# A change to a kernel

A Trainium2 kernel in Tile for eight cores. Each change is traced through the code before it is run; then its result is given, and at the end why.

## The inputs

From the reference program:

~~~python
D_MODEL = 2048
BATCH = 1
SEQ = 256
DEPTH = 2
N_MIXERS = 2
N_ATTN_LAYERS = (DEPTH + 1) // 2
N_REC_LAYERS = DEPTH // 2
N_HEADS = 16
HEAD_DIM = D_MODEL // N_HEADS
MOBA_BLOCK = 256
MOBA_TOPK = 3
Q_CHUNK = 32
NUM_BUCKETS = 32
MAX_DISTANCE = 4096
D_RNN = D_MODEL
N_GATE_BLOCKS = 16
GATE_BLOCK = D_RNN // N_GATE_BLOCKS
CONV_WIDTH = 4
LRU_C = 8.0
D_FF = 4 * D_MODEL
EPS = 1e-6
kernel_name = "moba_rglru_interleaved_trunk"
_drawn_inputs = setup_float32
def setup_float32(seed: int = 0) -> dict:
    key = jax.random.key(0)
    ks = jax.random.split(key, 20)
    f32 = jnp.float32
    nrm = lambda k, shape, s: jax.random.normal(k, shape, f32) * s
    u = jax.random.uniform(ks[13], (N_REC_LAYERS, D_RNN), f32, 0.9, 0.999)
    a0 = u ** (1.0 / LRU_C)
    lam = jnp.log(a0) - jnp.log1p(-a0)
    return {
        "x": nrm(ks[0], (BATCH, SEQ, D_MODEL), 1.0),
        "rel_bias": nrm(ks[1], (NUM_BUCKETS, N_HEADS), 0.5),
        "mix_norm": 1.0 + nrm(ks[2], (DEPTH, D_MODEL), 0.02),
        "mlp_norm": 1.0 + nrm(ks[3], (DEPTH, D_MODEL), 0.02),
        "final_norm": 1.0 + nrm(ks[4], (D_MODEL,), 0.02),
        "attn_w_qkv": nrm(ks[5], (N_ATTN_LAYERS, D_MODEL, 3 * N_HEADS * HEAD_DIM), D_MODEL ** -0.5),
        "attn_w_o": nrm(ks[6], (N_ATTN_LAYERS, N_HEADS * HEAD_DIM, D_MODEL), D_MODEL ** -0.5),
        "rec_w_in": nrm(ks[7], (N_REC_LAYERS, D_MODEL, 2 * D_RNN), D_MODEL ** -0.5),
        "rec_conv_w": nrm(ks[8], (N_REC_LAYERS, CONV_WIDTH, D_RNN), CONV_WIDTH ** -0.5),
        "rec_conv_b": nrm(ks[9], (N_REC_LAYERS, D_RNN), 0.01),
        "rec_w_rg": nrm(ks[10], (N_REC_LAYERS, N_GATE_BLOCKS, GATE_BLOCK, GATE_BLOCK), GATE_BLOCK ** -0.5),
        "rec_b_rg": nrm(ks[11], (N_REC_LAYERS, D_RNN), 0.01),
        "rec_w_ig": nrm(ks[12], (N_REC_LAYERS, N_GATE_BLOCKS, GATE_BLOCK, GATE_BLOCK), GATE_BLOCK ** -0.5),
        "rec_b_ig": nrm(ks[14], (N_REC_LAYERS, D_RNN), 0.01),
        "rec_lambda": lam,
        "rec_w_out": nrm(ks[15], (N_REC_LAYERS, D_RNN, D_MODEL), D_RNN ** -0.5),
        "mlp_w1": nrm(ks[16], (DEPTH, D_MODEL, D_FF), D_MODEL ** -0.5),
        "mlp_w2": nrm(ks[17], (DEPTH, D_FF, D_MODEL), D_FF ** -0.5),
    }
def setup_float32(seed=0):
    import zlib
    import numpy as np
    out = dict(_drawn_inputs(seed))
    spreads = {}
    factors = {'mix_norm': 3.576,
     'final_norm': 23.732,
     'rec_conv_b': 19.404,
     'rec_b_rg': 169.377,
     'rec_b_ig': 31.142,
     'mlp_norm': 5.136}
    for name, (base, spread) in spreads.items():
        noise = np.random.default_rng([zlib.crc32(name.encode()), seed]).standard_normal(out[name].shape)
        drawn = base * np.exp(spread * noise) if base else spread * noise
        out[name] = __import__('jax').numpy.asarray(drawn.astype(out[name].dtype))
    for name, factor in factors.items():
        out[name] = (out[name] * factor).astype(out[name].dtype)
    return out
def setup_inputs():
    return {k: jnp.asarray(v).astype(jnp.bfloat16) for k, v in setup_float32(0).items()}
~~~

## The kernel

This version passes the check below.

~~~python
import math
import ml_dtypes
import numpy as np
import concourse.bass as bass
import concourse.tile as tile
from concourse import mybir
BF = mybir.dt.bfloat16
F32 = mybir.dt.float32
ALU = mybir.AluOpType
ACTF = mybir.ActivationFunctionType
AX = mybir.AxisListType
ET = mybir.EngineType
G = [list(range(8))]
ALL8 = ("core_a", "core_b", "hbm")
EPS = 1e-6
D = 2048
T = 128
SCALE = 128.0 ** -0.5
BUCKET_START = [0, 1, 2, 3, 4, 5, 6, 7, 8, 9, 10, 11, 12, 13, 14, 15, 16, 23, 32, 46, 64, 91, 128, 182, 256]
def input_shard_spec():
    return {
        "rel_bias": (None, ALL8),
        "mlp_norm": (None, ALL8),
        "final_norm": (ALL8,),
        "attn_w_o": (None, None, ALL8),
        "rec_conv_w": (None, None, ALL8),
        "rec_conv_b": (None, ALL8),
        "rec_w_rg": (None, ALL8, None, None),
        "rec_b_rg": (None, ALL8),
        "rec_w_ig": (None, ALL8, None, None),
        "rec_b_ig": (None, ALL8),
        "rec_lambda": (None, ALL8),
        "rec_w_out": (None, None, ALL8),
        "mlp_w1": (None, None, ALL8),
    }
def bucket_rows():
    e = np.zeros((33, 384), np.float32)
    for i in range(384):
        dist = 255 - i
        if dist >= 0:
            b = max(j for j in range(24) if BUCKET_START[j] <= dist)
            e[b, i] = 1.0
        else:
            e[32, i] = -1e30
    return e.astype(ml_dtypes.bfloat16)
def kernel(tc, ins, outs):
    nc = tc.nc
    from contextlib import ExitStack
    with ExitStack() as es:
        cst = es.enter_context(tc.tile_pool(name="cst", bufs=1))
        wp = es.enter_context(tc.tile_pool(name="wp", bufs=1))
        ap = es.enter_context(tc.tile_pool(name="ap", bufs=1))
        rp = es.enter_context(tc.tile_pool(name="rp", bufs=1))
        pp = es.enter_context(tc.tile_pool(name="pp", bufs=4, space=bass.MemoryType.PSUM))
        dp = es.enter_context(tc.tile_pool(name="dp", bufs=1, space=bass.MemoryType.DRAM))
        es.enter_context(tc.manual_schedule(engines={ET.PE, ET.SP, ET.DVE, ET.Activation, ET.Pool}))
        body(nc, tc, ins, outs, cst, wp, ap, rp, pp, dp)
def body(nc, tc, ins, outs, cst, wp, ap, rp, pp, dp):
    V, S, PE, P = nc.vector, nc.scalar, nc.tensor, nc.gpsimd
    def bank(dt=F32, n=512, tag="b"):
        return pp.tile([128, n], dt, tag=tag, bufs=4, name="bank_" + tag)
    def bc(a, shape, axis):
        return a.unsqueeze(axis).to_broadcast(shape)
    issued = []
    def after(i, name):
        tc.add_manual_dep(
            i.ins, name, mybir.DependencyInfo(mybir.DependencyClass.Sync, mybir.DependencyReason.DATA), reason="order"
        )
    def wdma(out, in_, window=4):
        i = nc.sync.dma_start(out, in_)
        if len(issued) >= window:
            after(i, issued[-window].ins.name)
        issued.append(i)
        return i
    todo = []
    gate_ins = {}
    def pump(n, gate=None):
        for f in todo[:n]:
            i = f()
            if gate is not None:
                after(i, gate.ins.name)
                gate = None
        del todo[:n]
    def later(out, in_, window=4):
        todo.append(lambda: wdma(out, in_, window))
    x = ins["x"]
    idt = cst.tile([128, 256], BF, name="idt")
    identc = nc.inline_tensor(np.concatenate([np.eye(128), np.eye(128)[::-1]], 1).astype(ml_dtypes.bfloat16), name="idents")
    pid = nc.sync.partition_id()
    vec = cst.tile([16, 128], BF, name="vec")
    vecb = cst.tile([16, 128], BF, name="vecb")
    xin = [rp.tile([128, D], BF, tag="k8", bufs=4, name="xin%d" % c) for c in range(2)]
    for h in range(2):
        S.dma_start(xin[0][:, h * 1024:(h + 1) * 1024], x[0, 0:T, h * 1024:(h + 1) * 1024])
        if h == 0:
            S.dma_start(idt[:], identc[:, :])
            S.dma_start(vec[0:16, :], ins["mix_norm"][0, :].rearrange("(b c) -> b c", c=128))
    ones_b = cst.tile([128, 128], BF, name="ones_b")
    V.memset(ones_b[:], 1.0)
    def warm(n):
        ps = bank()
        for _ in range(n):
            PE.matmul(ps[:, 0:128], ones_b[:], ones_b[:], start=True, stop=True)
    P.dma_start(vecb[0:4, :], ins["mlp_norm"].rearrange("l (b c) -> (l b) c", c=128))
    P.dma_start(vecb[4:12, :], ins["rec_conv_w"].rearrange("o j (b c) -> (o j b) c", c=128))
    P.dma_start(vecb[12:14, :], ins["rec_conv_b"].rearrange("o (b c) -> (o b) c", c=128))
    P.dma_start(vecb[14:16, :], ins["rec_lambda"].rearrange("o (b c) -> (o b) c", c=128))
    rel = cst.tile([33, 2], BF, name="rel")
    V.memset(rel[:], 1.0)
    S.dma_start(rel[0:32, :], ins["rel_bias"][:, :])
    erow = cst.tile([33, 384], BF, name="erow")
    econst = nc.inline_tensor(bucket_rows(), name="bucket_rows")
    S.dma_start(erow[:], econst[:, :])
    ident, anti = idt[:, 0:128], idt[:, 128:256]
    identf = cst.tile([128, 128], F32, name="identf")
    V.tensor_copy(identf[:], ident)
    ones_f = cst.tile([128, 128], F32, name="ones_f")
    V.memset(ones_f[:], 1.0)
    mhalf = cst.tile([128, 1], F32, name="mhalf")
    V.memset(mhalf[:], -0.5)
    tiny = cst.tile([128, 1], F32, name="tiny")
    V.memset(tiny[:], 1e-30)
    epsc = cst.tile([128, 1], F32, name="epsc")
    V.memset(epsc[:], EPS)
    bpad = cst.tile([128, 512], BF, name="bpad")
    V.memset(bpad[:], 0.0)
    P.dma_start(bpad[0:1, 0:256], ins["rec_b_rg"][:, :])
    P.dma_start(bpad[0:1, 256:512], ins["rec_b_ig"][:, :])
    gfin = cst.tile([128, 256], BF, name="gfin")
    wqkv = []
    src = ins["attn_w_qkv"][0].rearrange("(kb p) (t c) -> kb p t c", p=128, t=3)
    for k in range(16):
        if k == 4:
            wdma(xin[1][:], x[0, T:2 * T, :], window=7)
        if k % 2 == 0:
            t2 = wp.tile([128, 2, 768], BF, tag="wA%d" % (k // 2), name="wqkv%d" % k)
        t = t2[:, k % 2, :].rearrange("p (t c) -> p t c", t=3)
        gate_ins["wqkv%d" % k] = wdma(t, src[k][:, :, bass.ds(pid * 256, 256)], window=7)
        wqkv.append(t)
    xs = ap.tile([128, 2, 256], BF, name="xs")
    wdma(xs[:], x[0].rearrange("(c p) d -> p c d", p=128)[:, :, bass.ds(pid * 256, 256)])
    vec2 = cst.tile([2, 128], BF, name="vec2")
    nc.sync.dma_start(vec2[:], ins["mix_norm"][1, bass.ds(pid * 256, 256)].rearrange("(b c) -> b c", c=128))
    def load_sq(name, key, window=4, parts=1):
        r = []
        s = ins[key][0].rearrange("(kb p) c -> p kb c", p=128)
        for k in range(4):
            t = wp.tile([128, 4, 256], BF, tag="sq%d" % k, name="%s%d" % (name, k))
            for q in range(parts):
                n = 4 // parts
                later(t[:, q * n:q * n + n, :], s[:, 4 * k + q * n:4 * k + q * n + n, :], window)
            r += [t[:, j, :] for j in range(4)]
        return r
    def load_w1(l, window=4, parts=1):
        r = {}
        sv = ins["mlp_w1"][l].rearrange("(kb p) c -> p kb c", p=128)
        n = 2 // parts
        for h in range(2):
            for k in range(8):
                t = wp.tile([128, 2, 512], BF, tag="w1_%d_%d" % (h, k), name="w1_%d_%d_%d" % (l, h, k))
                for q in range(parts):
                    later(t[:, q * n:q * n + n, :], sv[:, 2 * k + q * n:2 * k + q * n + n, h * 512:(h + 1) * 512],
                          window)
                r[h, 2 * k], r[h, 2 * k + 1] = t[:, 0, :], t[:, 1, :]
        return r
    def load_w2_rows():
        r = {}
        for h in range(2):
            for k in range(8):
                t = wp.tile([128, 1024], BF, tag="w2_%d_%d" % (h, k), name="w2r_%d_%d" % (h, k))
                for q in range(2):
                    later(t[:, q * 512:(q + 1) * 512], ins["mlp_w2"][
                        0, bass.ds(pid * 1024 + k * 128, 128), h * 1024 + q * 512:h * 1024 + (q + 1) * 512], 8)
                r[k, h] = t
        return r
    def load_w2_cols():
        r = {}
        sv = ins["mlp_w2"][1].rearrange("(r h j p) c -> h r p j c", r=8, h=2, j=4, p=128)
        for h in range(2):
            for k in range(8):
                t = wp.tile([128, 4, 256], BF, tag="w2_%d_%d" % (h, k), name="w2c_%d_%d" % (h, k))
                for q in range(2):
                    later(t[:, 2 * q:2 * q + 2, :], sv[h, k][:, 2 * q:2 * q + 2, bass.ds(pid * 256, 256)], 4 + h)
                for j in range(4):
                    r[h, k, j] = t[:, j, :]
        return r
    def load_win():
        r = []
        s = ins["rec_w_in"][0].rearrange("(kb two p) (t c) -> kb t p two c", p=128, t=2, two=2)
        for k in range(8):
            t = wp.tile([128, 2, 768], BF, tag="wA%d" % k, name="win%d" % k)
            tv = t[:, :, 0:512].rearrange("p two (t c) -> p two t c", t=2)
            for h in range(2):
                later(tv[:, :, h, :], s[k, h][:, :, bass.ds(pid * 256, 256)], 6)
            r += [tv[:, 0], tv[:, 1]]
        return r
    wo = load_sq("wo", "attn_w_o")
    w1 = [load_w1(0), None]
    w2r = load_w2_rows()
    win = load_win()
    later(gfin[:], ins["final_norm"][:].partition_broadcast(128), 5)
    wgate = wp.tile([128, 4, 128], BF, name="wgate")
    later(wgate[:, 0:2, :], ins["rec_w_rg"][0].rearrange("n c d -> c n d"), 3)
    later(wgate[:, 2:4, :], ins["rec_w_ig"][0].rearrange("n c d -> c n d"), 3)
    wout = load_sq("wout", "rec_w_out", 5, 2)
    w1[1] = load_w1(1, 4, 2)
    w2c = load_w2_cols()
    pump(8)
    vt = cst.tile([128, 36], F32, name="vt")
    gx0, gl0, gl1, gm1 = vt[:, 0:16], vt[:, 16:18], vt[:, 18:20], vt[:, 32:34]
    convb, lam = vt[:, 28:30], vt[:, 30:32]
    def vec_cols(lo, hi, src):
        vp = bank(BF, 1024)
        n = hi - lo
        PE.transpose(vp[:, 0:n], src, ident[0:n, 0:n])
        V.tensor_copy(vt[:, lo:hi], vp[:, 0:n])
    rtok, xT = [], []
    ssx = [cst.tile([128, 1], F32, name="ssx%d" % c) for c in range(2)]
    def x_in(c):
        xt = rp.tile([128, 16, T], BF, tag="recv%d" % c, bufs=2, name="xT%d" % c)
        for h in range(2):
            tp = bank(BF, 1024)
            for j in range(8):
                b = h * 8 + j
                PE.transpose(tp[:, j * 128:(j + 1) * 128], xin[c][:, b * 128:(b + 1) * 128], ident)
            if c == 0 and h == 0:
                vec_cols(0, 16, vec[0:16, :])
            V.tensor_tensor(
                xt[:, h * 8:h * 8 + 8, :],
                tp[:].rearrange("p (j t) -> p j t", t=T),
                bc(gx0[:, h * 8:h * 8 + 8], [128, 8, T], 2),
                op=ALU.mult,
            )
        xT.append(xt)
        sq = rp.tile([128, D], BF, tag="k8", bufs=4, name="sqx")
        S.activation(sq[:], xin[c][:], ACTF.Square, accum_out=ssx[c][:])
    def stats_x(c):
        rt = ap.tile([128, 1], F32, name="rtok%d" % c)
        V.tensor_scalar(rt[:], ssx[c][:], 1.0 / D, EPS, op0=ALU.mult, op1=ALU.add)
        P.tensor_tensor(rt[:], rt[:], mhalf[:], op=ALU.pow)
        rtok.append(rt)
    warm(24)
    x_in(0)
    warm(8)
    def bcast_row(col, name):
        dg = rp.tile([128, 128], F32, tag="dg", bufs=2, name="dg")
        V.tensor_scalar(dg[:], identf[:], col, None, op0=ALU.mult)
        ps = bank()
        PE.matmul(ps[:, 0:T], ones_f[:], dg[:], start=True, stop=True)
        return ps[:, 0:T]
    btoe = cst.tile([128, 2, 256], BF, name="btoe")
    def relpos():
        bp = bank()
        PE.matmul(bp[0:2, 0:384], rel[:], erow[:], start=True, stop=True)
        brow = cst.tile([2, 384], BF, name="brow")
        V.tensor_copy(brow[:], bp[0:2, 0:384])
        bdram = dp.tile([2, 384], BF, name="bdram")
        P.dma_start(bdram[:], brow[:])
        return bdram
    def relpos_load(bdram):
        bsrc = bdram[:]
        i = P.dma_start(btoe[:], bass.AP(bsrc.tensor, bsrc.offset, [[1, 128], [384, 2], [1, 256]]))
        after(i, gate_ins["wqkv13"].ins.name)
    def lam_consts():
        V.tensor_scalar(la[:], lam, -1.0, None, op0=ALU.mult)
        V.tensor_tensor(la[:], la[:], lam, op=ALU.max)
        S.activation(e[:], la[:], ACTF.Exp, scale=-1.0)
        V.tensor_scalar(w[:], e[:], 1.0, None, op0=ALU.add)
        V.tensor_scalar(dd[:], w[:], -1.0, None, op0=ALU.add)
        V.tensor_scalar(m[:], dd[:], 0.0, None, op0=ALU.is_equal)
        S.activation(ln[:], w[:], ACTF.Ln)
        S.activation(junk[:], tiny[:], ACTF.Tanh)
        V.tensor_tensor(ln[:], ln[:], m[:], op=ALU.add)
        V.tensor_tensor(dd[:], dd[:], m[:], op=ALU.add)
        V.reciprocal(dd[:], dd[:])
        V.tensor_tensor(ln[:], ln[:], dd[:], op=ALU.mult)
        V.tensor_tensor(e[:], e[:], ln[:], op=ALU.mult)
        V.tensor_scalar(c4[:], lam, 0.0, None, op0=ALU.min)
        V.tensor_tensor(c4[:], c4[:], e[:], op=ALU.subtract)
        V.tensor_scalar(c4[:], c4[:], 4.0, None, op0=ALU.mult)
    junk = cst.tile([128, 1], F32, name="junk")
    la, e, w, dd, m, ln, c4 = [cst.tile([128, 2], F32, name="lam%d" % i) for i in range(7)]
    rr = []
    def make_rr(c):
        ps = bcast_row(rtok[c][:], "r")
        r2 = rp.tile([128, 2, T], F32, tag="rg%d" % c, bufs=1, name="rr%d" % c)
        S.activation(r2[:, 0, :], ps, ACTF.Copy, scale=SCALE)
        S.activation(r2[:, 1, :], ps, ACTF.Copy)
        rr.append(r2)
    qkp, vps, qk, vv = [None, None], [None, None], [None, None], [None, None]
    def qkv_step(k, c):
        if k == 0:
            qkp[c], vps[c] = bank(tag="a"), bank(tag="a")
        for n in range(4):
            PE.matmul(
                qkp[c][:, n * 128:(n + 1) * 128],
                wqkv[k][:, n // 2, (n % 2) * 128:(n % 2 + 1) * 128],
                xT[c][:, k, :],
                start=(k == 0 and n == 0), stop=(k == 15), skip_group_check=True,
            )
        PE.matmul(vps[c][:, 0:256], xT[c][:, k, :], wqkv[k][:, 2, :], start=(k == 0), stop=(k == 15))
    def qkv_out(c):
        t = ap.tile([128, 2, 2, T], BF, name="qk%d" % c)
        V.tensor_tensor(
            t[:], qkp[c][:].rearrange("p (a h t) -> p a h t", a=2, h=2),
            bc(rr[c][:], [128, 2, 2, T], 2), op=ALU.mult,
        )
        qk[c] = t
        t = ap.tile([128, 256], BF, name="v%d" % c)
        S.activation(t[:], vps[c][:, 0:256], ACTF.Copy, scale=rtok[c][:])
        vv[c] = t
    xr = ap.tile([128, 2, 3 + 2 * T], BF, name="xr")
    cdiag = cst.tile([128, 8, 128], BF, name="cdiag")
    for k in range(16):
        qkv_step(k, 0)
        if k == 0:
            bdram = relpos()
        if k == 1:
            stats_x(0)
        if k == 3:
            x_in(1)
        if k == 5:
            vec_cols(16, 32, vecb[:])
            V.memset(xr[:, :, 0:3], 0.0)
            stats_x(1)
            relpos_load(bdram)
        if k == 8:
            make_rr(0)
        if k in (11, 13):
            qkv_step((k - 11) // 2, 1)
    qkv_out(0)
    class Group:
        n, block = 0, None
    def open_group(tiles, sems):
        close_group()
        outs_ = []
        for t in tiles:
            outs_ += [t[:, 0], t[:, 1]] if len(t.shape) == 4 else [t[:]]
        Group.block = tc.collective(replica_groups=G, shared_outs=outs_, sems=sems, stream="g%d" % Group.n)
        Group.cc = Group.block.__enter__()
        Group.left = list(Group.cc.sems)
        Group.n += 1
    def close_group():
        if Group.block is not None:
            assert not Group.left
            Group.block.__exit__(None, None, None)
            Group.block = None
    def exchange(dst, src, rearrange=None, repeat="R p f -> S p R f"):
        cc, sem = Group.cc, Group.left.pop(0)
        kw = dict(rearrange=rearrange) if rearrange else dict(repeat=repeat)
        inc = cc.remote_dma_broadcast_einops(dst, src, remote_sem=sem, **kw)
        cc.wait_inc(sem, inc, acquire=[dst])
    def recv_tile(c, name):
        return rp.tile([128, 2, 8, T], BF, tag="recv%d" % c, bufs=2, name=name)
    EVEN_ODD = list(range(0, 16, 2)) + list(range(1, 16, 2))
    def ss_tile(c):
        return rp.tile([128, 8, 1], F32, tag="ssall%d" % c, bufs=2, name="ssall")
    def scores(c):
        kw = T * (c + 1)
        sp = bank()
        spv = sp[:].rearrange("p (h k) -> p h k", h=2)
        for h in range(2):
            PE.matmul(spv[:, h, 0:kw], anti, btoe[:, h, 256 - kw:256], start=(h == 0), stop=False, skip_group_check=True)
            for kc in range(c + 1):
                PE.matmul(spv[:, h, kc * T:(kc + 1) * T], qk[c][:, 0, h, :], qk[kc][:, 1, h, :],
                          start=False, stop=True, skip_group_check=True)
        nmax = rp.tile([128, 2], F32, tag="nmax", bufs=2, name="nmax")
        V.tensor_reduce(nmax[:], spv[:, :, 0:kw], axis=AX.X, op=ALU.max, negate=True)
        pt = rp.tile([128, 2, 256], BF, tag="p", bufs=2, name="p")
        sm = rp.tile([128, 2], F32, tag="sm", bufs=2, name="sm")
        for h in range(2):
            S.activation(pt[:, h, 0:kw], spv[:, h, 0:kw], ACTF.Exp, bias=nmax[:, h:h + 1], accum_out=sm[:, h:h + 1])
        rs = rp.tile([128, 2], F32, tag="rs", bufs=2, name="rs")
        V.reciprocal(rs[:], sm[:])
        for h in range(2):
            V.tensor_scalar(pt[:, h, 0:kw], pt[:, h, 0:kw], rs[:, h:h + 1], None, op0=ALU.mult)
        return pt
    def p_transpose(c, pt):
        ptp = bank(BF, 1024)
        for h in range(2):
            for kc in range(c + 1):
                i = h * (c + 1) + kc
                PE.transpose(ptp[:, i * T:(i + 1) * T], pt[:, h, kc * T:(kc + 1) * T], ident)
        n = 2 * (c + 1) * T
        pT = rp.tile([128, 512], BF, tag="pT", bufs=1, name="pT")
        V.tensor_copy(pT[:, 0:n], ptp[:, 0:n])
        return pT
    def attend(c, pT, dst):
        for h in range(2):
            op = bank()
            for kc in range(c + 1):
                i = h * (c + 1) + kc
                PE.matmul(op[:, 0:T], vv[kc][:, h * 128:(h + 1) * 128], pT[:, i * T:(i + 1) * T],
                          start=(kc == 0), stop=(kc == c))
            o = rp.tile([128, T], BF, tag="o", bufs=4, name="o")
            gate_ins["o%d" % c] = S.copy(o[:], op[:, 0:T])
            exchange(dst[:, h], o[:])
    for k in range(2, 4):
        qkv_step(k, 1)
    pA = scores(0)
    for k in range(4, 9):
        qkv_step(k, 1)
    pA = p_transpose(0, pA)
    for k in range(9, 10):
        qkv_step(k, 1)
    oT = [recv_tile(c, "oT%d" % c) for c in range(2)]
    x1 = [recv_tile(0, "x1_0"), None]
    open_group([oT[0], x1[0], oT[1]], 6)
    attend(0, pA, oT[0])
    make_rr(1)
    for k in range(10, 16):
        qkv_step(k, 1)
    qkv_out(1)
    pump(3, gate_ins["o0"])
    res = []
    xsp = bank(BF, 1024)
    for c in range(2):
        for j in range(2):
            PE.transpose(xsp[:, (c * 2 + j) * T:(c * 2 + j + 1) * T], xs[:, c, j * 128:(j + 1) * 128], ident)
    for c in range(2):
        t = ap.tile([128, 2, T], F32, name="res%d" % c)
        V.tensor_copy(t[:].rearrange("p j t -> p (j t)"), xsp[:, c * 256:(c + 1) * 256])
        res.append(t)
    vec_cols(32, 34, vec2[:])
    def prep(c, g):
        rg = rp.tile([128, 2, T], F32, tag="rg%d" % c, bufs=1, name="rg")
        V.tensor_tensor(rg[:], res[c][:], bc(g, [128, 2, T], 2), op=ALU.mult)
        return rg
    def publish_half(c, src, g, rg, dst, j):
        mine = rp.tile([128, T], BF, tag="mine%d" % c, bufs=4, name="mine")
        i = V.scalar_tensor_tensor(mine[:], src, g[:, j:j + 1], rg[:, j, :], op0=ALU.mult, op1=ALU.add)
        exchange(dst[:, j], mine[:])
        return i
    def publish(c, srcs, g, rg, dst, name):
        for j in range(2):
            gate_ins[name] = publish_half(c, srcs[j], g, rg, dst, j)
    def settle(c, srcs):
        new = ap.tile([128, 2, T], F32, tag="resn%d" % c, bufs=2, name="resn")
        for j in range(2):
            V.tensor_tensor(new[:, j, :], srcs[j], res[c][:, j, :], op=ALU.add)
        sq = rp.tile([128, 256], BF, tag="sq%d" % c, bufs=2, name="sq")
        S.activation(sq[:], new[:].rearrange("p j t -> p (j t)"), ACTF.Square)
        res[c] = new
        return sq
    def publish_ss(c, sq, ssall):
        sp = bank()
        for j in range(2):
            PE.matmul(sp[:, 0:1], sq[:, j * T:(j + 1) * T], ones_b[:, 0:1], start=(j == 0), stop=(j == 1))
        ssm = rp.tile([128, 1], F32, tag="ssm%d" % c, bufs=2, name="ssm")
        V.tensor_copy(ssm[:], sp[:, 0:1])
        exchange(ssall[:], ssm[:])
    def stat(ssall, c, power):
        t = rp.tile([128, 1], F32, tag="st%d" % c, bufs=2, name="st")
        V.tensor_reduce(t[:], ssall[:].rearrange("p r f -> p (r f)"), axis=AX.X, op=ALU.add)
        V.tensor_scalar(t[:], t[:], 1.0 / D, EPS, op0=ALU.mult, op1=ALU.add)
        if power == -1.0:
            V.reciprocal(t[:], t[:])
        else:
            P.tensor_tensor(t[:], t[:], mhalf[:], op=ALU.pow)
        return t
    def diag(t):
        dg = rp.tile([128, 128], F32, tag="dg", bufs=2, name="dg")
        V.tensor_scalar(dg[:], identf[:], t[:], None, op0=ALU.mult)
        return dg
    def row(dg, c):
        ps = bank()
        PE.matmul(ps[:, 0:T], ones_f[:], dg[:], start=True, stop=True)
        o = rp.tile([128, T], F32, tag="srow%d" % c, bufs=2, name="srow")
        S.copy(o[:], ps[:, 0:T])
        return o
    def proj_cols(w, act, j):
        ps = bank(tag="a")
        for n, k in enumerate(EVEN_ODD):
            PE.matmul(ps[:, 0:T], w[k][:, j * 128:(j + 1) * 128], act[:, k % 2, k // 2, :],
                      start=(n == 0), stop=(n == 15))
        return ps[:, 0:T]
    def proj(w, act, between=None):
        ps = [bank(tag="a"), bank(tag="a")]
        for par in range(2):
            for j in range(2):
                for k in range(par, 16, 2):
                    PE.matmul(ps[j][:, 0:T], w[k][:, j * 128:(j + 1) * 128],
                              act[:, par, k // 2, :], start=(k == 0), stop=(k == 15))
            if par == 0 and between:
                between()
        return [p[:, 0:T] for p in ps]
    ss1, sq1 = [None, None], [None, None]
    pre = [prep(c, gl0) for c in range(2)]
    wps = []
    for j in range(2):
        wps.append(proj_cols(wo, oT[0], j))
        gate_ins["x1_0"] = publish_half(0, wps[j], gl0, pre[0], x1[0], j)
    sq1[0] = settle(0, wps)
    pB = scores(1)
    pump(5, gate_ins["x1_0"])
    pump(len(todo))
    def relu2(ps, dst, h):
        rl = rp.tile([128, 512], F32, tag="rl", bufs=1, name="rl")
        if h == 0:
            S.activation(rl[:], ps[:], ACTF.Relu)
            V.scalar_tensor_tensor(dst, ps[:], 0.0, rl[:], op0=ALU.max, op1=ALU.mult)
        else:
            V.tensor_scalar(rl[:], ps[:], 0.0, None, op0=ALU.max)
            S.activation(dst, rl[:], ACTF.Square)
    def w1_half(l, act, c, h, dst, hooks={}):
        ps = bank(tag="a")
        for n, k in enumerate(EVEN_ODD if h == 0 else range(16)):
            if n in hooks:
                hooks[n]()
            for f in range(4):
                PE.matmul(ps[:, f * T:(f + 1) * T], w1[l][h, k][:, f * 128:(f + 1) * 128],
                          act[:, k % 2, k // 2, :],
                          start=(n == 0 and f == 0), stop=(n == 15), skip_group_check=True)
        relu2(ps, dst, h)
    def w1_piece(c, h, hooks={}):
        piece = rp.tile([128, 512], BF, tag="hp", bufs=2, name="hp")
        w1_half(1, x3[c], c, h, piece[:], hooks)
        return piece
    def send_piece(c, h, piece):
        exchange(hg[c, h][:], piece[:])
    def w2_rows(hid, j, sh, hooks={}):
        ps = bank(tag="a")
        for k in range(8):
            if k in hooks:
                hooks[k]()
            for n in range(4):
                PE.matmul(ps[:, n * T:(n + 1) * T], w2r[k, sh][:, (2 * n + j) * 128:(2 * n + j + 1) * 128],
                          hid[:, k, :], start=(k == 0 and n == 0), stop=(k == 7), skip_group_check=True)
        return ps
    def spill(part, ps, j, sh, row):
        V.tensor_tensor(part[:, j, 4 * sh:4 * sh + 4, :], ps[:].rearrange("p (s t) -> p s t", t=T),
                        bc(row, [128, 4, T], 1), op=ALU.mult)
    def scatter(part, dst, j):
        exchange(dst[:, j], part[:, j], rearrange="R p S f -> S p R f")
    def fold(rcv, j):
        ps = bank()
        for r in range(8):
            PE.matmul(ps[:, 0:T], ident, rcv[:, j, r, :], start=(r == 0), stop=(r == 7))
        return ps[:, 0:T]
    class Rec:
        pass
    hid = [rp.tile([128, 8, T], BF, tag="hid", bufs=2, name="hid") for _ in range(2)]
    hv = [[hid[c][:, 4 * h:4 * h + 4, :].rearrange("p f t -> p (f t)") for h in range(2)] for c in range(2)]
    def late_o(k):
        if k == 0:
            pTB.append(p_transpose(1, pB))
        elif k == 1:
            attend(1, pTB[0], oT[1])
            pump(3, gate_ins["o1"])
            pump(len(todo))
        else:
            wps = proj(wo, oT[1])
            x1[1] = recv_tile(1, "x1_1")
            ss1[0], ss1[1] = ss_tile(0), ss_tile(1)
            open_group([x1[1], ss1[0], ss1[1]], 4)
            publish(1, wps, gl0, pre[1], x1[1], "x1_1")
            sq1[1] = settle(1, wps)
            publish_ss(0, sq1[0], ss1[0])
    pTB = []
    w1_half(0, x1[0], 0, 0, hv[0][0], {8: lambda: late_o(0), 11: lambda: late_o(1)})
    w1_half(0, x1[0], 0, 1, hv[0][1], {6: lambda: late_o(2)})
    lam_consts()
    for i in range(8):
        V.tensor_scalar(cdiag[:, i, :], ident, vt[:, 20 + i:21 + i], None, op0=ALU.mult)
    w1_half(0, x1[1], 1, 0, hv[1][0])
    publish_ss(1, sq1[1], ss1[1])
    st1 = [diag(stat(ss1[0], 0, -1.0)), None]
    w1_half(0, x1[1], 1, 1, hv[1][1])
    st1[1] = diag(stat(ss1[1], 1, -1.0))
    srow = [row(st1[0], 0), None]
    part = [rp.tile([128, 2, 8, T], BF, tag="k8", bufs=4, name="part") for _ in range(2)]
    rcv = [recv_tile(c, "p%d" % c) for c in range(2)]
    x2 = [recv_tile(c, "x2_%d" % c) for c in range(2)]
    ss2 = [ss_tile(c) for c in range(2)]
    open_group([rcv[0], x2[0], ss2[0]], 5)
    pre, fps = [None, None], [[None, None], [None, None]]
    for j in range(2):
        for sh in range(2):
            spill(part[0], w2_rows(hid[0], j, sh), j, sh, srow[0][:])
        scatter(part[0], rcv[0], j)
        if j == 0:
            srow[1] = row(st1[1], 1)
        pre[j] = prep(j, gm1)
    def rec_part(ps, c, half, par, js=(0, 1)):
        for j in js:
            for k in range(par, 16, 2):
                PE.matmul(ps[:, j * T:(j + 1) * T], win[k][:, half, j * 128:(j + 1) * 128],
                          x2[c][:, par, k // 2, :], start=(k == 0 and j == 0), stop=(k == 15),
                          skip_group_check=True)
    def v2(ps):
        return ps[:, 0:256].rearrange("p (j t) -> p j t", t=T)
    hst = [None, None]
    def rec_x(c, R):
        R.row = row(R.dg, c)
        V.tensor_tensor(xr[:, :, 3 + c * T:3 + (c + 1) * T], v2(R.psx), bc(R.row[:], [128, 2, T], 1), op=ALU.mult)
    def rec_conv(c, R):
        cps = bank()
        for j in range(2):
            for q in range(4):
                PE.matmul(cps[:, j * T:(j + 1) * T], cdiag[:, q * 2 + j, :], xr[:, j, c * T + q:c * T + q + T],
                          start=(q == 0), stop=(q == 3))
        R.xc = rp.tile([128, 2, T], F32, tag="xc", bufs=1, name="xc")
        R.xcb = rp.tile([128, 2, T], BF, tag="xcb", bufs=2, name="xcb")
        V.tensor_tensor(R.xcb[:], v2(cps), bc(convb, [128, 2, T], 2), op=ALU.add)
        for j in range(2):
            S.activation(R.xc[:, j, :], cps[:, j * T:(j + 1) * T], ACTF.Identity, bias=convb[:, j:j + 1])
    def t3(name, n=2):
        return rp.tile([128, n, T], F32, tag=name, bufs=1, name=name)
    def rec_gates(c, R):
        gps = [bank(), bank()]
        R.th = t3("th", 4)
        for w_, act in ((bpad, None), (wgate, R.xcb)):
            for g in range(4):
                o = gps[g // 2][:, (g % 2) * T:(g % 2 + 1) * T]
                if act is None:
                    PE.matmul(o, bpad[:, g * 128:(g + 1) * 128], ones_b[:], start=(g % 2 == 0), stop=False,
                              skip_group_check=True)
                else:
                    PE.matmul(o, wgate[:, g, :], R.xcb[:, g % 2, :], start=False, stop=True, skip_group_check=True)
        for g in range(2):
            S.activation(R.th[:, 2 * g:2 * g + 2, :].rearrange("p g t -> p (g t)"), gps[g][:, 0:256], ACTF.Tanh,
                         scale=0.5)
    def rec_decay(R):
        L, R.a, R.u, R.gi = t3("L"), t3("a"), t3("u"), t3("gi")
        V.scalar_tensor_tensor(L[:], R.th[:, 0:2, :], 1.0, bc(c4[:], [128, 2, T], 2), op0=ALU.add, op1=ALU.mult)
        R.tn = t3("tn")
        S.activation(R.a[:], L[:], ACTF.Exp)
        S.activation(R.tn[:], L[:], ACTF.Tanh, scale=-1.0)
        V.scalar_tensor_tensor(R.gi[:], R.th[:, 2:4, :], 1.0, R.xc[:], op0=ALU.add, op1=ALU.mult)
    def rec_root(R):
        u = R.u
        V.tensor_tensor(u[:], R.a[:], R.a[:], op=ALU.mult)
        V.scalar_tensor_tensor(u[:], u[:], 1.0, R.tn[:], op0=ALU.add, op1=ALU.mult)
        S.activation(u[:], u[:], ACTF.Sqrt, bias=tiny[:], scale=1.0)
    def rec_in(R):
        V.scalar_tensor_tensor(R.u[:], R.u[:], 0.5, R.gi[:], op0=ALU.mult, op1=ALU.mult)
    def gelu_a(R):
        R.gt, R.g2 = t3("gt"), t3("g2")
        V.tensor_tensor(R.gt[:], v2(R.psg), bc(R.row[:], [128, 2, T], 1), op=ALU.mult)
    def gelu_b(R):
        V.tensor_tensor(R.g2[:], R.gt[:], R.gt[:], op=ALU.mult)
    def gelu_c(R):
        V.scalar_tensor_tensor(R.g2[:], R.g2[:], 1.0 / 0.044715, R.gt[:], op0=ALU.add, op1=ALU.mult)
        S.activation(R.g2[:], R.g2[:], ACTF.Tanh, scale=0.044715 * math.sqrt(2.0 / math.pi))
    def gelu_d(R):
        V.scalar_tensor_tensor(R.gt[:], R.g2[:], 1.0, R.gt[:], op0=ALU.add, op1=ALU.mult)
    def rec_scan(c, R, j):
        if j == 0:
            hst[c] = ap.tile([128, 2, T], F32, tag="hh", bufs=2, name="hh")
        init = 0.0 if c == 0 else hst[0][:, j, T - 1:T]
        V.tensor_tensor_scan(hst[c][:, j, :], R.a[:, j, :], R.u[:, j, :], init, op0=ALU.mult, op1=ALU.add)
    def rec_y(c, R, dst, j):
        y = rp.tile([128, T], BF, tag="y", bufs=4, name="y")
        V.scalar_tensor_tensor(y[:], hst[c][:, j, :], 0.5, R.gt[:, j, :], op0=ALU.mult, op1=ALU.mult)
        exchange(dst[:, j], y[:])
    sq2, sq3 = [None, None], [None, None]
    R0, R1 = Rec(), Rec()
    def fold_publish(c, j):
        fps[c][j] = fold(rcv[c], j)
        publish_half(c, fps[c][j], gm1, pre[c], x2[c], j)
    def ss_x2(c):
        publish_ss(c, sq2[c], ss2[c])
    def w2b(j, sh, hooks={}):
        spill(part[1], w2_rows(hid[1], j, sh, hooks), j, sh, srow[1][:])
    fold_publish(0, 0)
    w2b(0, 0)
    fold_publish(0, 1)
    sq2[0] = settle(0, fps[0])
    w2b(0, 1, {7: lambda: ss_x2(0)})
    yT = [recv_tile(0, "y0"), None]
    open_group([rcv[1], x2[1], ss2[1], yT[0]], 7)
    scatter(part[1], rcv[1], 0)
    R0.psx = bank(tag="a")
    rec_part(R0.psx, 0, 0, 0)
    rec_part(R0.psx, 0, 0, 1)
    R0.dg = diag(stat(ss2[0], 0, -0.5))
    w2b(1, 0, {4: lambda: rec_x(0, R0), 7: lambda: rec_conv(0, R0)})
    fold_publish(1, 0)
    pre[0] = prep(0, gl1)
    rec_gates(0, R0)
    ps = w2_rows(hid[1], 1, 1)
    rec_decay(R0)
    rec_root(R0)
    spill(part[1], ps, 1, 1, srow[1][:])
    scatter(part[1], rcv[1], 1)
    S.activation(junk[:], tiny[:], ACTF.Tanh)
    R0.psg = bank(tag="a")
    rec_part(R0.psg, 0, 1, 0)
    rec_part(R0.psg, 0, 1, 1)
    rec_in(R0)
    rec_scan(0, R0, 0)
    rec_scan(0, R0, 1)
    gelu_a(R0)
    gelu_b(R0)
    R1.psx, R1.psg = bank(tag="a"), bank(tag="a")
    rec_part(R1.psx, 1, 0, 0, (0,))
    fold_publish(1, 1)
    sq2[1] = settle(1, fps[1])
    gelu_c(R0)
    rec_part(R1.psx, 1, 0, 0, (1,))
    rec_part(R1.psg, 1, 1, 0)
    ss_x2(1)
    gelu_d(R0)
    rec_y(0, R0, yT[0], 0)
    rec_y(0, R0, yT[0], 1)
    rec_part(R1.psx, 1, 0, 1)
    rec_part(R1.psg, 1, 1, 1)
    yT[1] = recv_tile(1, "y1")
    x3 = [recv_tile(c, "x3_%d" % c) for c in range(2)]
    pre[1] = prep(1, gl1)
    R1.dg = diag(stat(ss2[1], 1, -0.5))
    open_group([x3[0], yT[1], x3[1]], 6)
    wps = proj(wout, yT[0], lambda: rec_x(1, R1))
    publish(0, wps, gl1, pre[0], x3[0], "x3_0")
    rec_conv(1, R1)
    gelu_a(R1)
    gelu_b(R1)
    rec_gates(1, R1)
    gelu_c(R1)
    rec_decay(R1)
    rec_root(R1)
    sq3[0] = settle(0, wps)
    rec_in(R1)
    rec_scan(1, R1, 0)
    gelu_d(R1)
    rec_y(1, R1, yT[1], 0)
    rec_scan(1, R1, 1)
    rec_y(1, R1, yT[1], 1)
    def to_tok(c):
        t = rp.tile([128, 1], F32, tag="st%d" % c, bufs=2, name="st")
        V.tensor_reduce(t[:], ss3[c][:].rearrange("p r f -> p (r f)"), axis=AX.X, op=ALU.add)
        V.tensor_scalar(t[:], t[:], 1.0 / D, EPS, op0=ALU.mult, op1=ALU.add)
        inv = ap.tile([128, 1], F32, name="inv%d" % c)
        V.reciprocal(inv[:], t[:])
        ps = bank()
        for j in range(2):
            PE.transpose(ps[:, j * 128:(j + 1) * 128], res[c][:, j, :], identf[:])
        o = rp.tile([128, 256], F32, tag="wg%d" % c, bufs=1, name="rtk%d" % c)
        if c == 0:
            V.tensor_copy(o[:], ps[:, 0:256])
        else:
            V.tensor_scalar(o[:], ps[:, 0:256], t[:], None, op0=ALU.mult)
        return o, inv
    CUTS = ((slice(0, 256),), (slice(0, 160), slice(160, 256)))
    def fin_parts(c):
        f, at, r = fin[c][0][:].rearrange("p a r t -> p (a r t)"), 0, []
        for cs in CUTS[c]:
            n = cs.stop - cs.start
            r.append(f[:, at:at + 8 * n].rearrange("p (r d) -> p r d", r=8))
            at += 8 * n
        return r
    acc = [None, None]
    def w2_cols(c, h, qs=None):
        if h == 0:
            acc[c] = [bank(tag="a") for _ in CUTS[c]]
            for ps, cs in zip(acc[c], CUTS[c]):
                if c == 1:
                    PE.matmul(ps[:, 0:cs.stop - cs.start], identf[:], rtk[c][0][:, cs], start=True, stop=False)
        for r in range(8):
            for j in range(4):
                for q, cs in enumerate(CUTS[c]):
                    if qs is None or q in qs:
                        PE.matmul(acc[c][q][:, 0:cs.stop - cs.start], hg[c, h][:, r, j * T:(j + 1) * T],
                                  w2c[h, r, j][:, cs], start=(c == 0 and h == 0 and r == 0 and j == 0), stop=(h == 1 and r == 7 and j == 3))
    ssf = [cst.tile([128, len(CUTS[c])], F32, name="ssf%d" % c) for c in range(2)]
    def finish(c, q):
        inv, cs, ps = rtk[c][1], CUTS[c][q], acc[c][q]
        n = cs.stop - cs.start
        mine = rp.tile([128, n], BF, tag="minf%d" % q, bufs=2, name="minf")
        sq = rp.tile([128, 256], BF, tag="sq%d" % c, bufs=2, name="sq")
        scale = inv[:]
        if c == 0:
            V.scalar_tensor_tensor(rtk[0][0][:], ps[:, 0:n], inv[:], rtk[0][0][:], op0=ALU.mult, op1=ALU.add)
            ps, scale = rtk[0][0], 1.0
        S.activation(sq[:, 0:n], ps[:, 0:n], ACTF.Square, scale=scale, accum_out=ssf[c][:, q:q + 1])
        if q == len(CUTS[c]) - 1:
            exchange(fin[c][1][:], ssf[c][:])
        i = V.scalar_tensor_tensor(mine[:], ps[:, 0:n], scale, gfin[:, cs], op0=ALU.mult, op1=ALU.mult)
        exchange(fin_parts(c)[q], mine[:])
        return i
    def root(ssall, c):
        t = rp.tile([128, 1], F32, tag="st%d" % c, bufs=2, name="st")
        V.tensor_reduce(t[:], ssall[:].rearrange("p r f -> p (r f)"), axis=AX.X, op=ALU.add)
        S.activation(t[:], t[:], ACTF.Sqrt, scale=1.0 / D, bias=epsc[:])
        V.reciprocal(t[:], t[:])
        return t
    def normalize(c, r, first=None):
        y = rp.tile([128, 8, 256], BF, tag="k8", bufs=4, name="yo")
        n = 8 if c == 0 else 2
        for i, b in enumerate(range(0, 8, n)):
            V.tensor_scalar(y[:, b:b + n, CUTS[c][0]], fin_parts(c)[0][:, b:b + n, :], r[:], None, op0=ALU.mult)
            for cs, part in zip(CUTS[c][1:], fin_parts(c)[1:]):
                if i == 0:
                    V.tensor_scalar(y[:, b:b + n, cs], part[:, b:b + n, :], r[:], None, op0=ALU.mult)
                else:
                    S.activation(y[:, b:b + n, cs], part[:, b:b + n, :], ACTF.Copy, scale=r[:])
            if first:
                gate = first()
            i = (S if i == 3 else nc.sync).dma_start(
                outs[0][0, c * T:(c + 1) * T, b * 256:(b + n) * 256], y[:, b:b + n].rearrange("p r d -> p (r d)"))
            if first:
                after(i, gate.ins.name)
    def late_y():
        wps = proj(wout, yT[1])
        publish(1, wps, gl1, pre[1], x3[1], "x3_1")
        sq3[1] = settle(1, wps)
    def late_ss(c):
        publish_ss(c, sq3[c], ss3[c])
    ss3 = [ss_tile(c) for c in range(2)]
    hg = {(c, h): rp.tile([128, 8, 512], BF, tag="k8", bufs=4, name="hg%d%d" % (c, h))
          for c in range(2) for h in range(2)}
    pieces = [w1_piece(0, 0)]
    def after_y():
        late_y()
        open_group([hg[0, 0], ss3[0], hg[0, 1], ss3[1]], 4)
        send_piece(0, 0, pieces[0])
    pieces.append(w1_piece(0, 1, {9: after_y, 13: lambda: late_ss(0)}))
    send_piece(0, 1, pieces[1])
    late_ss(1)
    fin = [(recv_tile(c, "fin%d" % c), cst.tile([128, 8, len(CUTS[c])], F32, name="ssfa%d" % c)) for c in range(2)]
    open_group([hg[1, 0], hg[1, 1], *fin[0], *fin[1]], 7)
    send_piece(1, 0, w1_piece(1, 0))
    rtk = [to_tok(0), to_tok(1)]
    send_piece(1, 1, w1_piece(1, 1))
    w2_cols(0, 0)
    w2_cols(1, 0)
    w2_cols(0, 1)
    finish(0, 0)
    w2_cols(1, 1, (0,))
    r0 = root(fin[0][1], 0)
    finish(1, 0)
    w2_cols(1, 1, (1,))
    normalize(0, r0, lambda: finish(1, 1))
    normalize(1, root(fin[1][1], 1))
    close_group()
~~~

## The check

Each version is built for the chip and then run in the instruction-level simulator with its race detector on. The run must end, and the outputs must be finite and agree with the reference within bounds. A version can fail by a data race, a semaphore race, a deadlock, NaN or inf, wrong values, a read of memory that it has not written, or a refusal by the build. The simulator fills memory that was never written with NaN and refuses most reads of bytes that still belong to an earlier tile. Tile gives a tile its slot at its first write; tiles of one tag take their slots in the order in which the code first writes them, while other ready work may be reordered; a deadlock over slots is found when the kernel is built.

## Change 1, to the kernel above

~~~diff
--- before.py
+++ after.py
@@ -170,7 +170,8 @@
                 t = wp.tile([128, 1024], BF, tag="w2_%d_%d" % (h, k), name="w2r_%d_%d" % (h, k))
                 for q in range(2):
                     later(t[:, q * 512:(q + 1) * 512], ins["mlp_w2"][
-                        0, bass.ds(pid * 1024 + k * 128, 128), h * 1024 + q * 512:h * 1024 + (q + 1) * 512], 8)
+                        0, bass.ds(pid * 1024 + k * 128, 128), h * 1024 + q * 512:h * 1024 + (q + 1) * 512],
+                        5 if h == 0 and k < 5 else 8)
                 r[k, h] = t
         return r
     def load_w2_cols():
@@ -180,7 +181,7 @@
             for k in range(8):
                 t = wp.tile([128, 4, 256], BF, tag="w2_%d_%d" % (h, k), name="w2c_%d_%d" % (h, k))
                 for q in range(2):
-                    later(t[:, 2 * q:2 * q + 2, :], sv[h, k][:, 2 * q:2 * q + 2, bass.ds(pid * 256, 256)], 4 + h)
+                    later(t[:, 2 * q:2 * q + 2, :], sv[h, k][:, 2 * q:2 * q + 2, bass.ds(pid * 256, 256)], 5 + h)
                 for j in range(4):
                     r[h, k, j] = t[:, j, :]
         return r
@@ -260,7 +261,7 @@
     def relpos_load(bdram):
         bsrc = bdram[:]
         i = P.dma_start(btoe[:], bass.AP(bsrc.tensor, bsrc.offset, [[1, 128], [384, 2], [1, 256]]))
-        after(i, gate_ins["wqkv13"].ins.name)
+        after(i, gate_ins["wqkv11"].ins.name)
     def lam_consts():
         V.tensor_scalar(la[:], lam, -1.0, None, op0=ALU.mult)
         V.tensor_tensor(la[:], la[:], lam, op=ALU.max)
@@ -300,7 +301,7 @@
             )
         PE.matmul(vps[c][:, 0:256], xT[c][:, k, :], wqkv[k][:, 2, :], start=(k == 0), stop=(k == 15))
     def qkv_out(c):
-        t = ap.tile([128, 2, 2, T], BF, name="qk%d" % c)
+        t = ap.tile([128, 2, 2, T], F32, name="qk%d" % c)
         V.tensor_tensor(
             t[:], qkp[c][:].rearrange("p (a h t) -> p a h t", a=2, h=2),
             bc(rr[c][:], [128, 2, 2, T], 2), op=ALU.mult,
@@ -407,11 +408,11 @@
     x1 = [recv_tile(0, "x1_0"), None]
     open_group([oT[0], x1[0], oT[1]], 6)
     attend(0, pA, oT[0])
+    def prep(c, g):
+        rg = rp.tile([128, 2, T], F32, tag="rg%d" % c, bufs=1, name="rg")
+        V.tensor_tensor(rg[:], res[c][:], bc(g, [128, 2, T], 2), op=ALU.mult)
+        return rg
     make_rr(1)
-    for k in range(10, 16):
-        qkv_step(k, 1)
-    qkv_out(1)
-    pump(3, gate_ins["o0"])
     res = []
     xsp = bank(BF, 1024)
     for c in range(2):
@@ -422,10 +423,11 @@
         V.tensor_copy(t[:].rearrange("p j t -> p (j t)"), xsp[:, c * 256:(c + 1) * 256])
         res.append(t)
     vec_cols(32, 34, vec2[:])
-    def prep(c, g):
-        rg = rp.tile([128, 2, T], F32, tag="rg%d" % c, bufs=1, name="rg")
-        V.tensor_tensor(rg[:], res[c][:], bc(g, [128, 2, T], 2), op=ALU.mult)
-        return rg
+    pre = [prep(c, gl0) for c in range(2)]
+    for k in range(10, 16):
+        qkv_step(k, 1)
+    qkv_out(1)
+    pump(3, gate_ins["o0"])
     def publish_half(c, src, g, rg, dst, j):
         mine = rp.tile([128, T], BF, tag="mine%d" % c, bufs=4, name="mine")
         i = V.scalar_tensor_tensor(mine[:], src, g[:, j:j + 1], rg[:, j, :], op0=ALU.mult, op1=ALU.add)
@@ -485,7 +487,6 @@
                 between()
         return [p[:, 0:T] for p in ps]
     ss1, sq1 = [None, None], [None, None]
-    pre = [prep(c, gl0) for c in range(2)]
     wps = []
     for j in range(2):
         wps.append(proj_cols(wo, oT[0], j))
~~~

### Trace

1. The hunks, in order.
 - `load_w2_rows`: window 8 becomes 5 for h=0, k<5 (tags `w2_0_0`..`w2_0_4`).
 - `load_w2_cols`: window 4+h becomes 5+h.
 - `relpos_load`: the gate moves from `wqkv13` to `wqkv11`.
 - `qkv_out`: `qk%d` becomes F32 in pool `ap`, 1024 to 2048 bytes each.
 - `prep` is defined right after `attend(0, ...)`. `make_rr(1)` stays. The steps k=10..15, `qkv_out(1)` and `pump(3, ...)` move below the `res` transposes and `vec_cols(32, 34, ...)`. `pre = [prep(c, gl0) ...]` lands between them, with tags `rg0` and `rg1`.
 - The old `pre` line before `wps = []` goes.

2. Windows: can a DMA wait on a later one? `wdma` uses `issued[-window]`, always an earlier entry, and far more than 6 entries exist by then. The edges only point backwards; the buffers keep their tags and Tile's own dependencies.

3. Gate `wqkv11`: `gate_ins["wqkv%d" % k]` is filled for all 16 k before `relpos_load` runs at k=5. The name exists. The `bdram` write and the `btoe` readers remain tracked through their tiles.

4. F32 `qk`: are the operands legal? In `scores`, `qk[c][:, 0, h, :]` and `qk[kc][:, 1, h, :]` are both F32, a matched pair of [128,128]. `anti` and `btoe` stay bf16 in their own matmul, and PSUM accumulates in FP32 as the Trainium skill's TensorE page states. `spv` starts with h=0 and `start=True`; the flags are unchanged. Both `qk` tiles are written by DVE before their scores.

5. Space, in bytes per partition with small tiles at 32.
 - `wp`: 24576+8192+32768+32768+1024 = 99328.
 - `rp`: `k8` 4×8192, `recv` 4×4096, the rest about 37824, giving 86976.
 - `ap`: xs 1024, qk 4096, v 1024, xr 1056, res 2048, resn 4096, hh 2048, rtok and inv 128, giving 15520.
 - `cst`: about 9472.
 - The sum is 211296 against the about 208 KiB the SBUF page gives as usable. It fits by about 1,500 bytes.

6. Names in the moved block: `prep` reads `res[c]`, filled in the loop just above, and `gl0 = vt[:, 16:18]`, written by `vec_cols(16, 32, ...)` at k=5. `gm1` from `vec_cols(32, 34)` is used much later. PSUM tag `a` holds `qkp[0]`, `vps[0]`, `qkp[1]`, `vps[1]`; the moved transposes take tag `b`, so no bank wait arises between the two.

7. Tag `rg0`, bufs=1: `make_rr(0)` writes `rr0` there, through `r2 = rp.tile(..., tag="rg%d" % c, bufs=1, ...)`. Its last reader is `bc(rr[c][:], ...)` in `qkv_out(0)`, which comes long before the moved `pre`. So `prep(0)` gets its slot.

8. Tag `rg1`, bufs=1: `make_rr(1)` has ScalarE write `rr1` into the only slot, 1024 bytes. The reader of `rr1` is the DVE `tensor_tensor` in `qkv_out(1)`, `bc(rr[c][:], [128, 2, 2, T], 2)`. In the new text the order is: `make_rr(1)`, the `res` copies, `vec_cols`, `prep(0)`, `prep(1)`, k=10..15, `qkv_out(1)`.
 `prep(1)` also asks for tag `rg1` and its first write is `V.tensor_tensor(rg[:], res[c][:], ...)`. That write needs `rr1` released, and the release depends on all accessors of `rr1`, the read in `qkv_out(1)` included.

9. Can that DVE read go first? Both instructions are on `nc.vector`, and the body runs under `tc.manual_schedule(engines={ET.PE, ET.SP, ET.DVE, ET.Activation, ET.Pool})`, which names DVE, so the written order is taken to hold there. The skill's TensorE page calls the DVE queue strict FIFO. `prep(1)` stands ahead of the `qkv_out(1)` multiply and waits for a slot that only this multiply can free. The two wait on each other.
 In the earlier order `qkv_out(1)` came before any `prep`, so the slot was free.

10. Could another slot or an early release help? The tag has `bufs=1`, and the two tiles share the shape [128, 2, T] F32, so there is one slot. `rr1` and the `rg` of `prep(1)` are separate tiles of one tag, and the write waits until `rr1` is released, so `prep(1)` cannot write over `rr1` silently as a wrong value.

11. The remaining places: `pump(3, gate_ins["o0"])` runs after `attend(0, ...)` set that key, and the later `publish_half(0, ..., pre[0], ...)` finds `pre` defined. Nothing else closes a loop.

12. Weighing: windows, gate, fp32 scores and space hold on the printed lines, the space narrowly. The cycle over slot `rg1` is fixed by the written DVE order and does not depend on timing. It should be met while the kernel is built, before any value is computed. The only doubt is whether `manual_schedule` lets DVE work move past a blocked write; its name and engine list speak against that. The forecast is a deadlock over tag `rg1`.

Verdict before the run: it deadlocks (chance of passing: 4 in 100).

### Result

The version deadlocked.

~~~text
concourse.bass_interp.DeadlockException: Deadlock detected!
Tile rg_586 (needed by I-587, InstTensorTensor from kernel.py::413) is waiting for a slot of tag 'rg1' of pool 'rp' (bufs=1); all of that tag's slots are held by rr1_569.
If the tiles on a line above must be live at the same time, raise bufs= for their tag or give some of them another tag.
Core 0, ins I-619, InstTensorTensor from kernel.py::305 deadlocked waiting for instruction I-587, InstTensorTensor from kernel.py::413 to start in instruction I-619
Core 0, ins I-643, InstTensorScalarPtr from kernel.py::433 deadlocked waiting for instruction I-619, InstTensorTensor from kernel.py::305 to start in instruction I-643
Core 0, ins I-644, InstRemoteDMABroadcastHostgenTriggerAnt from kernel.py::352 deadlocked waiting for instruction I-643, InstTensorScalarPtr from kernel.py::433 to complete in instruction I-644
Core 0, ins I-645, InstRemoteWaitInc from kernel.py::353 deadlocked waiting for instruction I-644, InstRemoteDMABroadcastHostgenTriggerAnt from kernel.py::352 to complete in instruction I-645
Core 0, ins I-664, InstTensorScalarPtr from kernel.py::433 deadlocked waiting for instruction I-643, InstTensorScalarPtr from kernel.py::433 to start in instruction I-664
Core 0, ins I-665, InstRemoteDMABroadcastHostgenTriggerAnt from kernel.py::352 deadlocked waiting for instruction I-664, InstTensorScalarPtr from kernel.py::433 to complete in instruction I-665
Core 0, ins I-665, InstRemoteDMABroadcastHostgenTriggerAnt from kernel.py::352 deadlocked waiting for instruction I-645, InstRemoteWaitInc from kernel.py::353 to start in instruction I-665
Core 0, ins I-666, InstRemoteWaitInc from kernel.py::353 deadlocked waiting for instruction I-665, InstRemoteDMABroadcastHostgenTriggerAnt from kernel.py::352 to complete in instruction I-666
Core 0, ins I-668, InstTensorTensor from kernel.py::442 deadlocked waiting for instruction I-664, InstTensorScalarPtr from kernel.py::4
~~~

## Trying a fix

Steps 8 and 9 found it: `rr1_569` holds the `bufs=1` slot of `rg1`, I-587 is `prep(1)`'s multiply and I-619 is `qkv_out(1)`'s, queued behind it. `prep(1)` must follow `qkv_out(1)`; `prep(0)` stays early, and a second slot would cost scarce space.

~~~diff
--- before.py
+++ after.py
@@ -424,8 +424,9 @@
         res.append(t)
     vec_cols(32, 34, vec2[:])
-    pre = [prep(c, gl0) for c in range(2)]
+    pre = [prep(0, gl0)]
     for k in range(10, 16):
         qkv_step(k, 1)
     qkv_out(1)
+    pre.append(prep(1, gl0))
     pump(3, gate_ins["o0"])
     def publish_half(c, src, g, rg, dst, j):
~~~

The last reader of `rr1` now precedes the write that needs its slot, and both entries of `pre` exist before `publish_half` reads them. No tile is added, so the counted total stays about 1,500 bytes under the limit. What remains is the narrow space total, or a fault the deadlock hid in the fp32 matmuls within a bf16 accumulation group. Both look sound from the lines, so a pass is likely. Chance of passing: 85 in 100.

The patched version passed the check.

It was not run on a chip. The pass bears out the cause, and both faults that the forecast feared, space and the fp32 score matmuls, did not appear. The patch cures the cycle. It gives up one part of the change, the early place of `prep(1)`; `prep(0)` stays ahead of steps 10 to 15. The windows and the `wqkv11` gate passed only together with the rest.

## Why change 1 failed

The deciding rule comes from the code and the message: with one slot to a tag, the last reader of the tile that holds it has to be written before the next tile's first write when both are on one manually ordered engine. Before the change all of `pre` stood after `qkv_out(1)`, which protected these lines. `prep(0)` is harmless early, because `qkv_out(0)` has already read `rr0`.

On a chip. The build stops while the instructions are being ordered, so no program exists and nothing reaches a chip.

The trace in hindsight. The forecast was right, and steps 8 and 9 decided it. Step 12's doubt, whether DVE work may move past the blocked write, is settled by the message: the multiply waits for `prep(1)`'s write "to start".

Step 5's total "211296" rests on "about 37824" and "about 9472", whose terms it does not print. The patched version keeps the F32 `qk` tiles and adds no tile, and it passed, so the tiles fit. For the check, that pass also clears the F32 score matmuls, and the windows and the `wqkv11` gate as they stand together.

To carry over. When a change moves a tile's first write earlier, list the tiles sharing its tag and `bufs`, and check that no access to the slot's present holder has to wait for that write, either because it is written after it on the same manually ordered engine or through a chain of dependencies over other engines.
